# A change to a kernel

A Trainium2 kernel in raw Bass for eight cores. Each change is traced through the code before it is run; then its result is given, and at the end why.

## The inputs

From the reference program:

~~~python
D_MODEL = 1024
BATCH = 8
SEQ = 2048
DEPTH = 1
HEAD_DIM = 64
ATTN_GROUPS = ((128, 1), (512, 4), (2048, 16))
HEADS_PER_GROUP = 8
N_HEADS = HEADS_PER_GROUP * len(ATTN_GROUPS)
ATTN_WIDTH = N_HEADS * HEAD_DIM
ATTN_OUT = HEADS_PER_GROUP * HEAD_DIM
POOL_WINDOWS = (2, 4, 8, 16)
POOL_WIDTH = D_MODEL // 2
POOL_GROUP = POOL_WIDTH // len(POOL_WINDOWS)
D_FF = ((8 * D_MODEL // 3 + 255) // 256) * 256
ROPE_THETA = 10000.0
RMS_EPS = 1e-6
Q_BLOCK = 64
NEG_INF = -1e30
IN_SPLITS = (POOL_WIDTH, ATTN_WIDTH, ATTN_WIDTH, ATTN_WIDTH, D_MODEL, D_MODEL)
IN_WIDTH = sum(IN_SPLITS)
kernel_name = "hybrid_pool_dilated_attn_gated_encoder"
def setup_inputs(seed: int = 0) -> dict:
    key = jax.random.key(seed)
    ks = jax.random.split(key, 16)
    f32 = jnp.float32
    def w(k, shape, fan_in):
        return jax.random.normal(k, shape, f32) * (fan_in ** -0.5)
    def gain(k):
        return 1.0 + 0.05 * jax.random.normal(k, (DEPTH, D_MODEL), f32)
    return {
        "x": jax.random.normal(ks[0], (BATCH, SEQ, D_MODEL), f32),
        "norm_mix_pre": gain(ks[1]),
        "w_in": w(ks[2], (DEPTH, D_MODEL, IN_WIDTH), D_MODEL),
        "w_pool_grp": w(ks[3], (DEPTH, len(POOL_WINDOWS), POOL_GROUP, POOL_GROUP), POOL_GROUP),
        "pool_scale": 1.0 + 0.1 * jax.random.normal(ks[4], (DEPTH, POOL_WIDTH), f32),
        "w_pool_br": w(ks[5], (DEPTH, POOL_WIDTH, D_MODEL), POOL_WIDTH),
        "w_attn_br": w(ks[6], (DEPTH, ATTN_OUT, D_MODEL), ATTN_OUT),
        "w_out": w(ks[7], (DEPTH, D_MODEL, D_MODEL), D_MODEL),
        "norm_mix_post": gain(ks[8]),
        "norm_ffn_pre": gain(ks[9]),
        "w_ffn_gate": w(ks[10], (DEPTH, D_MODEL, D_FF), D_MODEL),
        "w_ffn_up": w(ks[11], (DEPTH, D_MODEL, D_FF), D_MODEL),
        "w_ffn_down": w(ks[12], (DEPTH, D_FF, D_MODEL), D_FF),
        "norm_ffn_post": gain(ks[13]),
    }
~~~

## The kernel

This version passes the check below. Parts that the changes do not touch are left out, as marked.

~~~python
import numpy as np
from contextlib import ExitStack
import concourse.bass as bass
import concourse.mybir as mybir
from concourse.bass_utils import run_bass_kernel_spmd
F32 = mybir.dt.float32
BF16 = mybir.dt.bfloat16
ALU = mybir.AluOpType
AF = mybir.ActivationFunctionType
S = 2048
D = 1024
NT = 16
DFF = 2816
NF = 22
EPS = 1e-6
POOL_R = (1, 2, 4, 8)
GROUP_DIL = (1, 4, 16)
ARENA_WORDS = 52900
_CACHE = {}
class Tracker:
    def __init__(self, nc, es):
        self.nc = nc
# ... lines 23 to 26 left out
        self.seen = {e: {} for e in self.q}
# ... lines 28 to 32 left out
    def _mk(self, name):
        self.sem[name] = self.es.enter_context(self.nc.semaphore(name))
        self.cnt[name] = 0
# ... lines 36 to 47 left out
    def _waits(self, eng, deps):
        need = {}
        for (s, v) in deps:
            if eng == "pe" and s == "pe":
                continue
            if s == "pe" and v > self.cnt["pe"]:
                raise AssertionError("wait on a future PE mark")
            if self.seen[eng].get(s, 0) < v:
                need[s] = max(need.get(s, 0), v)
        for s, v in need.items():
            self.seen[eng][s] = v
            sem = self.sem[s]
            self.log.append((eng, "wait", s, v))
            self.q[eng].append(lambda e, sem=sem, v=v: e.wait_ge(sem, v))
    def _record(self, tok, reads, writes):
        for r in reads:
            d = self.readers.setdefault(r, {})
            d[tok[0]] = max(d.get(tok[0], 0), tok[1])
        for w in writes:
            self.lastw[w] = tok
            self.readers[w] = {}
    def op(self, eng, fn, reads=(), writes=(), mark=True):
        psr = tuple(r for r in reads if isinstance(r, tuple) and r[0] == "ps")
        if psr:
            writes = tuple(writes) + psr
        self._waits(eng, self._deps(reads, writes))
        if mark:
            self.cnt[eng] += 1
            sem = self.sem[eng]
            self.q[eng].append(lambda e, fn=fn, sem=sem: fn(e).then_inc(sem, 1))
            tok = (eng, self.cnt[eng])
        else:
            self.q[eng].append(lambda e, fn=fn: fn(e))
            tok = (eng, self.cnt[eng] + 1)
        self.log.append((eng, "op", tok, mark))
        self._record(tok, reads, writes)
    def dma(self, qeng, key, fn, reads=(), writes=()):
# ... lines 85 to 88 left out
        sem = self.sem[key]
        self.q[qeng].append(lambda e, fn=fn, sem=sem: fn(e).then_inc(sem, 16))
        self.log.append((qeng, "dma", (key, self.cnt[key]), True))
        self._record((key, self.cnt[key]), reads, writes)
    def retoken(self, key, resources):
        for r in resources:
            self.lastw[r] = (key, self.cnt[key])
    def inherit(self, new, old):
        got = {}
        for o in old:
            t = self.lastw.get(o)
            for s, v in ([t] if t else []) + list(self.readers.get(o, {}).items()):
                got[s] = max(got.get(s, 0), v)
        for n in new:
            d = self.readers.setdefault(n, {})
            for s, v in got.items():
                d[s] = max(d.get(s, 0), v)
    def barrier(self):
        deps = [(s, c) for s, c in self.cnt.items() if c > 0]
        for eng in self.q:
            self._waits(eng, deps)
def build_program(dbg=None, stop_after=99):
    nc = bass.Bass("TRN2", target_bir_lowering=False)
    def din(name, shape):
        return nc.dram_tensor(name, list(shape), F32, kind="ExternalInput").ap()
# ... lines 114 to 124 left out
    c_cs = din("c_cs", (128, 4096))
    c_bf = din("c_bf", (128, 704))
    c_band = din("c_band", (128, 4608))
    c_icnt = din("c_icnt", (128, 1536))
    c_mask = din("c_mask", (128, 2560))
    y = nc.dram_tensor("y", [S, D], F32, kind="ExternalOutput").ap()
    dbg_out = {}
    if dbg:
        for name, shape in dbg.items():
            dbg_out[name] = nc.dram_tensor("dbg_" + name, list(shape), F32, kind="ExternalOutput").ap()
    with ExitStack() as es:
        arena = es.enter_context(nc.sbuf_tensor("arena", [128, ARENA_WORDS], F32))
        ps = es.enter_context(nc.psum_tensor("ps", [128, 4096], F32))
        tk = Tracker(nc, es)
        _CACHE['tk'] = tk
        def f32v(off, n):
            return arena[:, off:off + n]
        def bfv(off, nwords):
            return arena[:, off:off + nwords].bitcast(BF16)
        def bank(k, n=1):
            return ps[:, k * 512:(k + n) * 512]
        def MM(out, lhsT, rhs, start=True, stop=True, reads=(), writes=(), mark=False, shared=False):
            if shared:
                tk.op("pe", lambda e: e.matmul(out, lhsT=lhsT, rhs=rhs, start=start, stop=stop, skip_group_check=True),
                      reads, writes, mark)
            else:
                tk.op("pe", lambda e: e.matmul(out, lhsT=lhsT, rhs=rhs, start=start, stop=stop), reads, writes, mark)
        def TR(out, in_, reads=(), writes=(), mark=False):
            tk.op("pe", lambda e: e.transpose(out, in_, ident), reads, writes, mark)
        def ACT(out, in_, func, reads=(), writes=(), scale=None, accum_out=None):
            kw = {}
            if scale is not None:
                kw["scale"] = scale
            if accum_out is not None:
                kw["accum_out"] = accum_out
            tk.op("act", lambda e: e.activation(out=out, in_=in_, func=func, **kw), reads, writes)
        def TT(out, in0, in1, op, reads=(), writes=(), eng="dve"):
            tk.op(eng, lambda e: e.tensor_tensor(out=out, in0=in0, in1=in1, op=op), reads, writes)
        def STT(out, in0, scalar, in1, op0, op1, reads=(), writes=()):
            tk.op("dve", lambda e: e.scalar_tensor_tensor(out=out, in0=in0, scalar=scalar, in1=in1, op0=op0, op1=op1),
                  reads, writes)
        def TS(out, in0, s1, s2, op0, op1=None, reads=(), writes=()):
            if op1 is None:
                tk.op("dve", lambda e: e.tensor_scalar(out=out, in0=in0, scalar1=s1, scalar2=None, op0=op0), reads, writes)
            else:
                tk.op("dve", lambda e: e.tensor_scalar(out=out, in0=in0, scalar1=s1, scalar2=s2, op0=op0, op1=op1),
                      reads, writes)
        def VCOPY(out, in_, reads=(), writes=()):
            tk.op("dve", lambda e: e.tensor_copy(out=out, in_=in_), reads, writes)
        def RCP(out, in_, reads=(), writes=()):
            tk.op("dve", lambda e: e.reciprocal(out=out, in_=in_), reads, writes)
        def MEMSET(out, val, reads=(), writes=()):
            tk.op("dve", lambda e: e.memset(out, val), reads, writes)
        def DMA(qeng, key, out, in_, reads=(), writes=()):
            tk.dma(qeng, key, lambda e: e.dma_start(out=out, in_=in_), reads, writes)
        dump_n = [0]
        def DUMP(name, src, res):
            if name in dbg_out:
                tk.barrier()
                dst = dbg_out[name]
                DMA("pool", "c0", dst, src, reads=res, writes=("dbg" + name,))
                tk.barrier()
        O_HT = 0
        O_C1 = 8192
        O_SM = 13312
        A = 13824
        hT = bfv(O_HT, 8192).rearrange("p (c t) -> p c t", c=8)
        smbf = bfv(O_SM, 352)
        rotR = smbf[:, 0:128]
        ident = smbf[:, 128:256]
        mask3 = smbf[:, 256:640]
        onesb = smbf[:, 640:704]
        psc = f32v(O_SM + 352, 4)
        stat = f32v(O_SM + 360, 128)
        O_V = A + 8192
        O_QK = A + 20480
        O_WR = A + 28672
        O_WV = A + 32768
        O_CS = A + 34816
        oattnT = bfv(A, 4096).rearrange("p (j t) -> p j t", j=4)
        mixedT = bfv(A + 4096, 4096).rearrange("p (g t) -> p g t", g=4)
        stat_i = [0]
        epsb = stat[:, 120:121]
        MEMSET(epsb, EPS, writes=("epsb",))
        onesf = stat[:, 56:120]
        MEMSET(onesf, 1.0, writes=("onesf",))
        ACT(stat[:, 121:122], epsb, AF.Ln, reads=("epsb",), writes=("warm",))
        ACT(stat[:, 122:123], epsb, AF.Exp, reads=("epsb",), writes=("warm",))
        def rstd_act(src_ap, src_res, junk_ap, junk_res):
# ... lines 214 to 216 left out
            r = ("stat", k)
            tk.op("pool", lambda e: e.memset(st[:, 0:1], 0.0), (), (r,))
            ACT(junk_ap, src_ap, AF.Square, reads=src_res + (r,), writes=junk_res + (r,), accum_out=st[:, 0:1])
            tk.op("act", lambda e: e.activation(out=st[:, 1:2], in_=st[:, 0:1], func=AF.Ln, bias=epsb, scale=1.0 / D),
                  (r, "epsb"), (r,))
            ACT(st[:, 2:3], st[:, 1:2], AF.Exp, reads=(r,), writes=(r,), scale=-0.5)
            return st[:, 2:3], r
        g0 = f32v(O_C1, 1024)
        Wu = bfv(O_QK + 2048, 2048).rearrange("p (c f) -> p c f", c=8)
        band = bfv(O_QK + 4096, 2304).rearrange("p (g v e t) -> p g v e t", g=4, v=3, e=3)
        icnt = f32v(O_QK + 6400, 1536).rearrange("p (g v t) -> p g v t", g=4, v=3)
        wgrp = bfv(O_QK + 7936, 256).rearrange("p (g d) -> p g d", g=4)
        DMA("pool", "c0", smbf, c_bf, writes=("smbf",))
        DMA("pool", "c0", band.rearrange("p g v e t -> p (g v e t)"), c_band, writes=("C1b",))
        tk.retoken("c0", ("smbf", "C1b"))
        def late_consts():
            DMA("sp", "c2", g0, gains[0:1, :].partition_broadcast(128), writes=("C1g",))
        def late_consts2():
            DMA("sp", "c1", psc, pscale, writes=("psc",))
            DMA("sp", "c1", f32v(O_QK + 6400, 1536), c_icnt, writes=("C1i",))
            tk.retoken("c1", ("psc", "C1i"))
        DMA("pool", "w6", Wu, w_in[:, 0:512].rearrange("(c p) f -> p c f", p=128), writes=("Wu",))
        DMA("pool", "w7", wgrp, w_pgrp.rearrange("(g c) d -> c g d", c=128), writes=("wgrp",))
        wring = [bfv(O_WR + i * 512, 512).rearrange("p (c f) -> p c f", c=8) for i in range(8)]
        Wv = [bfv(O_WV + i * 1024, 1024).rearrange("p (c f) -> p c f", c=8) for i in range(2)]
        units = [(jp, g) for jp in range(4) for g in range(3)]
        def issue_qk(u):
            jp, g = units[u]
            fc = g * 4 + jp
            for m, off in enumerate((512, 2048)):
                s_ = (u % 4) * 2 + m
                DMA("pool", "w%d" % s_, wring[s_],
                    w_in[:, off + fc * 128: off + (fc + 1) * 128].rearrange("(c p) f -> p c f", p=128),
                    writes=(("wr", s_),))
        def issue_v(w):
            half, g = divmod(w, 3)
            c0 = 3584 + g * 512 + half * 256
            DMA("pool", "v%d" % (w % 2), Wv[w % 2], w_in[:, c0:c0 + 256].rearrange("(c p) f -> p c f", p=128),
                writes=(("Wv", w % 2),))
        xring = [f32v(O_V + 7168 + i * 1024, 1024) for i in range(3)]
        hbf = [bfv(O_V + 10240 + i * 512, 512) for i in range(3)]
        gb = [0]
        def gbank():
            k = gb[0] % 8
            gb[0] += 1
            return k
        def to_featmajor(i, src_bf, src_res, dstT):
            k = gbank()
            pb = bank(k).bitcast(BF16).rearrange("p (c t) -> p c t", c=8)
            for c in range(8):
                TR(pb[:, c, :], src_bf[:, c * 128:(c + 1) * 128], reads=src_res + ("smbf",), writes=(("ps", k),),
                   mark=(c == 7))
            ACT(dstT[:, :, i * 128:(i + 1) * 128], pb, AF.Copy, reads=(("ps", k),), writes=(("hT", i),))
        u_tok = bfv(A, 4096).rearrange("p (i f) -> p i f", i=16)
        p1st = {}
        def p1_s1(i):
            sl = i % 3
            DMA("sp", "x%d" % sl, xring[sl], x[i * 128:(i + 1) * 128, :], writes=(("xr", sl),))
            hb = hbf[i % 3]
            p1st[i] = rstd_act(xring[sl], (("xr", sl),), hb, (("hbf", i % 3),))
        def p1_s2(i):
            sl = i % 3
            hb = hbf[i % 3]
            rs, rr = p1st.pop(i)
            STT(hb, xring[sl], rs, g0, ALU.mult, ALU.mult, reads=(("xr", sl), rr, "C1g"), writes=(("hbf", i % 3),))
        def p1_s3(i):
            hb = hbf[i % 3]
            k = i % 4
            pb = bank(k).bitcast(BF16).rearrange("p (c t) -> p c t", c=8)
            for c in range(8):
                TR(pb[:, c, :], hb[:, c * 128:(c + 1) * 128], reads=(("hbf", i % 3), "smbf"), writes=(("ps", k),),
                   mark=(c == 7))
        def p1_s4(i):
            k = i % 4
            pb = bank(k).bitcast(BF16).rearrange("p (c t) -> p c t", c=8)
            if i % 2 == 0:
                ACT(hT[:, :, i * 128:(i + 1) * 128], pb, AF.Copy, reads=(("ps", k),), writes=(("hT", i),))
            else:
                VCOPY(hT[:, :, i * 128:(i + 1) * 128], pb, reads=(("ps", k),), writes=(("hT", i),))
        def p1_s5(i):
            k = 4 + i % 4
            for c in range(8):
                MM(bank(k), hT[:, c, i * 128:(i + 1) * 128], Wu[:, c, :], start=(c == 0), stop=(c == 7),
                   reads=(("hT", i), "Wu"), writes=(("ps", k),), mark=(c == 7))
        def p1_s6(i):
            k = 4 + i % 4
            VCOPY(u_tok[:, i, :], bank(k), reads=(("ps", k),), writes=(("u", i),))
        for t in range(NT + 5):
            for stg, fn in enumerate((p1_s1, p1_s2, p1_s3, p1_s4, p1_s5, p1_s6)):
                if 0 <= t - stg < NT:
                    fn(t - stg)
                if t == 0 and stg == 0:
                    late_consts()
                if t == 2 and stg == 0:
                    late_consts2()
        HT_ALL = tuple(("hT", i) for i in range(NT))
        DUMP("hT", hT[:, 0, :], HT_ALL)
        def _rest():
            grpT = bfv(O_V + 3072, 4096).rearrange("p (g t) -> p g t", g=4)
            masks = bfv(O_C1, 1280)
            qs = [bfv(O_C1 + 1280 + i * 256, 256) for i in range(3)]
            den = [f32v(O_C1 + 2048 + i * 512, 512) for i in range(2)]
            PT = [bfv(O_C1 + 3072 + i * 256, 256) for i in range(6)]
            cosT = f32v(O_CS, 2048)
            sinT = f32v(O_CS + 2048, 2048)
            QT = [bfv(O_QK + s_ * 2048, 1024) for s_ in range(4)]
            KT = [bfv(O_QK + s_ * 2048 + 1024, 1024) for s_ in range(4)]
            Vf = [bfv(O_V + s_ * 3072, 3072) for s_ in range(4)]
            Vn = [v_.rearrange("p (n j x) -> p n j x", n=NT, j=2) for v_ in Vf]
            issue_qk(0)
            issue_v(0)
            tk.inherit(("C1m", ("qs", 0), ("qs", 1), ("qs", 2)), ("C1g",))
            DMA("pool", "c4", f32v(O_CS, 4096), c_cs, writes=("cs",))
            DMA("pool", "c0", masks, c_mask, writes=("C1m",))
            issue_v(1)
            for u in range(1, 4):
                issue_qk(u)
            def vones(s_):
                tk.op("pool", lambda e, o_=Vn[s_][:, :, :, 64:128]: e.memset(o_, 1.0), (), (("Vone", s_),))
            vones(0)
            pbanks = [[6, 7, 2, 3, 4, 5]]
            pb_i = [0]
            qs_i = [0]
            pendR = []
            gring = wring
            def issue_gates(dc):
                for i_, off in enumerate((5120, 6144)):
                    s_ = (2 * dc + i_) % 8
                    DMA("pool", "w%d" % s_, gring[s_],
                        w_in[:, off + dc * 128: off + (dc + 1) * 128].rearrange("(c p) f -> p c f", p=128),
                        writes=(("wr", s_),))
            clock = [0.0]
            def flush_R(lag=0.0):
                while pendR and pendR[0][5] + lag <= clock[0]:
                    k, q_, dst, res, src, _ = pendR.pop(0)
                    MM(bank(k), rotR, qs[q_], start=False, stop=True, reads=(("qs", q_), "smbf"), writes=(("ps", k),),
                       mark=True, shared=True)
                    ACT(dst, src, AF.Copy, reads=(("ps", k),), writes=(res,))
            def pbank():
                k = pbanks[0][pb_i[0] % len(pbanks[0])]
                pb_i[0] += 1
                while any(p_[0] == k for p_ in pendR):
                    clock[0] = max(clock[0], pendR[0][5])
                    flush_R()
                return k
            def qk_step(u, m, tb, after=None):
                jp, g = units[u]
                slot = u % 4
                buf = (QT, KT)[m][slot]
                k = pbank()
                s_ = slot * 2 + m
                for c in range(8):
                    MM(bank(k), wring[s_][:, c, :], hT[:, c, tb * 512:(tb + 1) * 512], start=(c == 0), stop=(c == 7),
                       reads=(("wr", s_),) + HT_ALL[4 * tb:4 * tb + 4], writes=(("ps", k),), mark=(c == 7))
                    if c < 7:
                        yield 1.0
                q_ = qs_i[0] % 3
                qs_i[0] += 1
                tsl = slice(tb * 512, (tb + 1) * 512)
                TT(qs[q_], bank(k), sinT[:, tsl], ALU.mult, reads=(("ps", k), "cs"), writes=(("qs", q_),))
                TT(bank(k), bank(k), cosT[:, tsl], ALU.mult, reads=("cs",), writes=(("ps", k),))
                if m == 1 and g == 0:
                    dst, src = buf[:, tsl], bank(k)
                elif m == 1 and g == 1:
                    dst = buf.rearrange("p (c l) -> p c l", c=4)[:, :, tb * 128:(tb + 1) * 128]
                    src = bank(k).rearrange("p (l c) -> p c l", c=4)
                else:
                    dst = buf.rearrange("p (c b a) -> p c b a", c=4, b=4)[:, :, :, tb * 32:(tb + 1) * 32]
                    src = bank(k).rearrange("p (a b c) -> p c b a", b=4, c=4)
                made[("u", u)] = made.get(("u", u), 0) + 1
                pendR.append((k, q_, dst, ("QK", slot, m, tb), src, clock[0]))
                if m == 1 and tb == 3:
                    if u + 4 < 12:
                        issue_qk(u + 4)
                    else:
                        issue_gates(u - 8)
                yield 1.0
# ... lines 394 to 421 left out
            def u_steps(u):
                return [lambda m=m, tb=tb: qk_step(u, m, tb) for m in range(2) for tb in range(4)]
            def w_steps(w):
                return [lambda n2=n2: v_step(w, n2) for n2 in range(8)]
            HOLD = {0: 2, 1: 1}
            made = {}
            def need(key, i):
                while made.get(key, 0) < 8:
                    assert run(1.0, lambda: pick(i))
            RLAG = 11.0
# ... lines 432 to 471 left out
            def pool_grp(g, tb):
                k = pool_bank()
                MM(bank(k), wgrp[:, g, :], grpT[:, g, tb * 512:(tb + 1) * 512],
                   reads=tuple(("grp", g, 4 * tb + j) for j in range(4)) + ("wgrp",), writes=(("ps", k),), mark=True)
                TS(mixedT[:, g, tb * 512:(tb + 1) * 512], bank(k), psc[:, g:g + 1], None, ALU.mult,
                   reads=(("ps", k), "psc"), writes=(("mixT", g, tb),))
            pl_i = [0]
            def pool_bank():
                k = pl_i[0] % 2
                pl_i[0] += 1
                return k
            pq = [(g, tb) for g in range(4) for tb in range(4)]
            pro = w_steps(0) + u_steps(0)
            for i in range(18):
                if i < 16:
                    pool_band(*pq[i])
                    run(8.0, lambda: pro.pop(0) if pro else None)
                if i >= 2:
                    pool_grp(*pq[i - 2])
            run(1000.0, lambda: pro.pop(0) if pro else None)
            clock[0] += 100.0
            flush_R()
            MIX_ALL = tuple(("mixT", g, tb) for g in range(4) for tb in range(4))
            u_old = tuple(("u", i) for i in range(NT))
            p1_old = (tuple(("grp", g, i) for g in range(4) for i in range(NT)) + tuple(("xr", i) for i in range(3)) +
                      tuple(("hbf", i) for i in range(3)))
            c_old = ("Wu", "C1b", "C1i", "wgrp")
            tk.inherit(tuple(("PT", i) for i in range(6)), ("C1g",))
            tk.inherit(tuple(("Vone", s_) for s_ in (1, 2, 3)), p1_old)
            tk.inherit(tuple(("QK", s_, m, tb) for s_ in (1, 2, 3) for m in range(2) for tb in range(4)), c_old)
            tk.inherit(tuple(("oat", j, hh) for j in range(4) for hh in range(2)), u_old)
            for s_ in (1, 2, 3):
                vones(s_)
            pbanks[0] = [5, 6, 7]
            sbanks = [4]
            def qwin(g, n):
                if g == 0:
                    return min(max(8 * n - 4, 0), 112)
                return min(max(32 * (n % 4) - 16, 0), 64)
            groups = []
            for jp in range(4):
                for hh in range(2):
                    for g in range(3):
                        gt = 4 if g == 2 else 2
                        for b in range(NT // gt):
                            groups.append((jp, hh, g, list(range(b * gt, (b + 1) * gt))))
            NG = len(groups)
            sc_i = [0]
            pt_i = [0]
            live = {}
            def emit_S(i):
                jp, hh, g, tl = groups[i]
                slot = (jp * 3 + g) % 4
                pr = slice(hh * 64, (hh + 1) * 64)
                k = sbanks[sc_i[0] % len(sbanks)]
                sc_i[0] += 1
                W = 512 // len(tl)
                qk = tuple(("QK", slot, m, tb) for m in range(2) for tb in range(4))
                need(("u", jp * 3 + g), i)
                if any(p_[3] in qk for p_ in pendR):
                    flush_R(-1000.0)
                Qv = QT[slot].rearrange("p (c b a) -> p c b a", c=4, b=4)
                for m, n in enumerate(tl):
                    o_ = bank(k)[:, m * W:(m + 1) * W]
                    if g == 0:
                        a0 = qwin(0, n)
                        r_ = Qv[pr, :, :, a0:a0 + 16]
                        o_ = o_.rearrange("p (c b a) -> p c b a", c=4, b=4)
                    elif g == 1:
                        a0 = qwin(1, n)
                        r_ = Qv[pr, n // 4, :, a0:a0 + 64]
                        o_ = o_.rearrange("p (b a) -> p b a", b=4)
                    else:
                        r_ = Qv[pr, n // 4, n % 4, :]
                    MM(o_, KT[slot][pr, n * 128:(n + 1) * 128], r_, reads=qk, writes=(("ps", k),), mark=(m == len(tl) - 1))
                p_ = pt_i[0] % 6
                pt_i[0] += 1
                assert p_ not in live.values()
                live[i] = p_
                ACT(PT[p_], bank(k), AF.Exp, reads=(("ps", k),), writes=(("PT", p_),), scale=0.125)
                if g == 2:
                    m0 = 2048
                else:
                    nt = NT if g == 0 else 4
                    m0 = g * 1024 + (0 if tl[0] % nt == 0 else (512 if tl[-1] % nt == nt - 1 else 256))
                TT(PT[p_], PT[p_], masks[:, m0:m0 + 512], ALU.mult, reads=(("PT", p_), "C1m"), writes=(("PT", p_),))
            dn_i = [0]
            def emit_norm(jp, hh, c):
                orow = slice(64 * hh, 64 * hh + 64)
                drow = slice(64 - 64 * hh, 128 - 64 * hh)
                d_ = dn_i[0] % 2
                dn_i[0] += 1
                ACT(den[d_][orow, :], bank(c)[drow, :], AF.Ln, reads=(("ps", c),), writes=(("den", d_),))
                ACT(den[d_][orow, :], den[d_][orow, :], AF.Exp, reads=(("den", d_),), writes=(("den", d_),), scale=-1.0)
                TT(oattnT[orow, jp, :].rearrange("p (a b c) -> p c b a", b=4, c=4)[:, c, :, :],
                   bank(c)[orow, :].rearrange("p (b a) -> p b a", b=4),
                   den[d_][orow, :].rearrange("p (b a) -> p b a", b=4), ALU.mult,
                   reads=(("ps", c), ("den", d_)), writes=(("oat", jp, hh),))
            def emit_PV(i):
                jp, hh, g, tl = groups[i]
                w = (jp // 2) * 3 + g
                s_ = w % 4
                need(("w", w), i)
                p_ = live.pop(i)
                W = 512 // len(tl)
                for m, n in enumerate(tl):
                    lh = Vf[s_][:, (n * 2 + jp % 2) * 192 + hh * 64:(n * 2 + jp % 2) * 192 + hh * 64 + 128]
                    rd = (("PT", p_), ("V", s_, n // 2), ("Vone", s_))
                    lastm = (m == len(tl) - 1)
                    if g == 0:
                        a0 = qwin(0, n)
                        for c in range(4):
                            MM(bank(c).rearrange("p (b a) -> p b a", b=4)[:, :, a0:a0 + 16], lh,
                               PT[p_][:, m * W + c * 64:m * W + (c + 1) * 64].rearrange("p (b a) -> p b a", b=4),
                               start=(n == 0), stop=False, reads=rd, writes=(("ps", c),), mark=(lastm and c == 3), shared=True)
                    elif g == 1:
                        a0 = qwin(1, n)
                        c = n // 4
                        MM(bank(c).rearrange("p (b a) -> p b a", b=4)[:, :, a0:a0 + 64], lh,
                           PT[p_][:, m * W:(m + 1) * W].rearrange("p (b a) -> p b a", b=4),
                           start=False, stop=False, reads=rd, writes=(("ps", c),), mark=lastm, shared=True)
                    else:
                        c = n // 4
                        MM(bank(c)[:, (n % 4) * 128:(n % 4 + 1) * 128], lh, PT[p_][:, m * W:(m + 1) * W],
                           start=False, stop=lastm, reads=rd, writes=(("ps", c),), mark=lastm, shared=True)
                if g == 2:
                    emit_norm(jp, hh, tl[0] // 4)
            jobs = []
            def add(steps, rel, due):
                for n_, s_ in enumerate(steps):
                    jobs.append([rel, due, len(jobs), s_])
            add(w_steps(1), 0, 6)
            add(u_steps(1), 0, 5)
            add(w_steps(2), 0, 14)
            add(u_steps(2), 0, 13)
            for u in range(3, 12):
                jp, g = units[u]
                free = (jp - 1) * 40 + {0: -1, 1: 28, 2: 36}[g]
                add(u_steps(u), max(free, 0), jp * 40 + 8 * g - 3)
            add(w_steps(3), 0, 78)
            add(w_steps(4), 69, 87)
            add(w_steps(5), 77, 95)
            def pick(i):
                av = [j_ for j_ in todo if j_[0] <= i]
                if not av:
                    return None
                todo.remove(av[0])
                return av[0][3]
            NSG = 14
# ... lines 621 to 624 left out
            def gslot(n):
                return n if n < NSG else (n - NSG) % 8
# ... lines 627 to 649 left out
            def pace(i):
                if i < 14:
                    return 18.4
                best = 1e9
                if i >= NG:
                    return 2.0
                for r in [r_ for r_ in rels if r_ > i] + [NG]:
                    best = min(best, 8.0 * sum(1 for j_ in todo if j_[0] < r) / (r - i))
                return max(best, 2.0)
            Wpb = bfv(O_WV, 2048).rearrange("p (g d) -> p g d", g=4)
            Wab = bfv(O_QK, 2048).rearrange("p (j d) -> p j d", j=4)
            pv_at = {}
            for i in range(NG):
                extra = HOLD.get(i % 20, 0) if i >= 20 else 0
                pv_at.setdefault(min(i + 1 + extra, NG), []).append(i)
            emit_S(0)
            for i in range(NG + 1):
                if i + 1 < NG and len(sbanks) > 1:
                    emit_S(i + 1)
                goal = clock[0] + pace(i)
# ... lines 670 to 672 left out
                if cur[0] is None and not todo:
                    clock[0] = goal + 10.0
                    flush_R()
                    sbanks = [4, 5, 6]
                if i + 1 < NG and (len(sbanks) == 1 or i + 1 not in live):
                    emit_S(i + 1)
                for q_ in pv_at.get(i, ()):
                    emit_PV(q_)
                if i == 122:
                    tk.inherit(("Wpb",), (("Wv", 0), ("Wv", 1)))
                    DMA("pool", "w8", Wpb, w_pbr.rearrange("(g c) d -> c g d", c=128), writes=("Wpb",))
                    tk.inherit(("Wab",), tuple(("QK", 0, m, tb) for m in range(2) for tb in range(4)))
                    DMA("pool", "w9", Wab, w_abr.rearrange("(j p) d -> p j d", p=128), writes=("Wab",))
            DUMP("oattnT", oattnT[0:64, 0, :], (("oat", 0, 0),))
            yield
            msumT = bfv(O_V, 8192).rearrange("p (c t) -> p c t", c=8)
            Wout = bfv(O_V + 8192, 4096).rearrange("p (c d) -> p c d", c=8)
            tt_ = [f32v(O_QK + 2048 + i * 512, 512) for i in range(4)]
            v_old = tuple(("V", s_, n2) for s_ in range(4) for n2 in range(8)) + tuple(("Vone", s_) for s_ in range(4))
            tk.inherit(tuple(("ms", dc, tb) for dc in range(8) for tb in range(4)), v_old)
            tk.inherit(tuple(("tt", i) for i in range(4)), tuple(("QK", 1, m, tb) for m in range(2) for tb in range(4)))
            tk.inherit(tuple(("C1g", j) for j in range(3)),
                       ("C1m",) + tuple(("qs", i) for i in range(3)) + tuple(("den", i) for i in range(2)) +
                       tuple(("PT", i) for i in range(6)))
            for j in range(3):
                DMA("sp", "c1", f32v(O_C1 + j * 1024, 1024), gains[j + 1:j + 2, :].partition_broadcast(128), writes=(("C1g", j),))
            tk.retoken("c1", tuple(("C1g", j) for j in range(3)))
            pbanks[0] = [4, 5, 6, 7]
            ab_i = [0]
            LOOK = 4
# ... lines 703 to 705 left out
            for idx in range(32):
# ... lines 707 to 716 left out
                while g_done[0] < min(2 * idx + 2 + LOOK, 64):
                    for _ in g_step(g_done[0], True):
                        pass
                kA, kB = [2 * (ab_i[0] % 2), 2 * (ab_i[0] % 2) + 1]
                ab_i[0] += 1
                for j in range(4):
                    MM(bank(kB), Wab[:, j, dc * 128:(dc + 1) * 128], oattnT[:, j, tsl], start=(j == 0),
                       stop=(j == 3), reads=("Wab", ("oat", j, 0), ("oat", j, 1)), writes=(("ps", kB),),
                       mark=(j == 3))
                for g in range(4):
                    MM(bank(kA), Wpb[:, g, dc * 128:(dc + 1) * 128], mixedT[:, g, tsl], start=(g == 0), stop=(g == 3),
                       reads=("Wpb", ("mixT", g, tb)), writes=(("ps", kA),), mark=(g == 3))
                for o_, kk in ((0, kA), (1, kB)):
                    n = 2 * idx + o_
                    s_ = gslot(n)
                    t_ = n % 4
                    if n in raw:
                        ACT(sg[s_], sg[s_], AF.Sigmoid, reads=(("sg", s_),), writes=(("sg", s_),))
                    TT(tt_[t_], bank(kk), sg[s_], ALU.mult, reads=(("ps", kk), ("sg", s_)), writes=(("tt", t_),))
                TT(msumT[:, dc, tsl], tt_[(2 * idx) % 4], tt_[(2 * idx + 1) % 4], ALU.add,
                   reads=(("tt", (2 * idx) % 4), ("tt", (2 * idx + 1) % 4)), writes=(("ms", dc, tb),))
            DUMP("msumT", msumT[:, 0, :], tuple(("ms", 0, tb) for tb in range(4)))
            yield
            tk.barrier()
            xring2 = [f32v(A + i * 1024, 1024) for i in range(3)]
            tileA = [f32v(A + 3072 + i * 1024, 1024) for i in range(2)]
            tileB = [f32v(A + 22528 + i * 1024, 1024) for i in range(4)]
            hbf2 = [bfv(A + 5120 + i * 512, 512) for i in range(3)]
            g1 = f32v(O_C1, 1024)
            g2 = f32v(O_C1 + 1024, 1024)
            g3 = f32v(O_C1 + 2048, 1024)
            h2T = hT
            big_i = [0]
            tl_i = [0]
# ... lines 751 to 771 left out
                DMA("sp", "ys%d" % (i % 4), y[i * 128:(i + 1) * 128, :], tileB[tb_], reads=(("tB", tb_),),
                    writes=(("y", i),))
            def p4_s3(i):
                d_ = p4[i]
                tb_ = d_["tb"]
                hb = hbf2[i % 3]
                d_["rs2"], d_["rr2"] = rstd_act(tileB[tb_], (("tB", tb_),), hb, (("hbf", i % 3),))
            def p4_s4(i):
                d_ = p4[i]
                tb_ = d_["tb"]
                hb = hbf2[i % 3]
                STT(hb, tileB[tb_], d_["rs2"], g2, ALU.mult, ALU.mult, reads=(("tB", tb_), d_["rr2"], ("C1g", 1)),
                    writes=(("hbf", i % 3),))
# ... lines 785 to 868 left out
                DMA("sp", "ys%d" % (i % 2), y[i * 128:(i + 1) * 128, :], tile3[tb_], reads=(("tile", tb_),),
                    writes=(("y", i),))
# ... lines 871 to 887 left out
        def _(e):
            for f_ in tk.q["pe"]:
                f_(e)
        @block.scalar
        def _(e):
            for f_ in tk.q["act"]:
                f_(e)
        @block.vector
        def _(e):
            for f_ in tk.q["dve"]:
                f_(e)
        @block.gpsimd
        def _(e):
            for f_ in tk.q["pool"]:
                f_(e)
        @block.sync
        def _(e):
            for f_ in tk.q["sp"]:
                f_(e)
    return nc
def _constants():
# ... lines 909 to 932 left out
    band = np.zeros((128, 4, 3, 3, 128), f32)
    icnt = np.zeros((128, 4, 3, 128), f32)
    for g, r in enumerate(POOL_R):
        for v, i in enumerate((0, 1, NT - 1)):
            T = 128 * i + np.arange(128)
# ... lines 938 to 948 left out
    def m0(off):
        return (np.abs(ii - (16 * (a16 + off) + 4 * b4 + c4)) <= 64).astype(f32).reshape(128, 256)
    def m1(off):
        a64 = np.arange(64)[None, None, :]
        return (np.abs(ii[:, 0] - (4 * (a64 + off) + b4[:, 0].reshape(1, 4, 1))) <= 64).astype(f32).reshape(128, 256)
# ... lines 954 to 957 left out
def _get_nc():
    if "nc" not in _CACHE:
        _CACHE["nc"] = build_program()
    return _CACHE["nc"]
# ... lines 962 to 986 left out
def kernel(**inputs):
    nc = _get_nc()
    in_maps = make_in_maps(inputs, 8)
    res = run_bass_kernel_spmd(nc, in_maps, core_ids=list(range(8)))
    out = np.stack([np.asarray(r["y"], dtype=np.float32) for r in res.results], axis=0)
    return out
~~~

## The check

Each version is built for the chip and then run in the instruction-level simulator with its race detector on. The run must end, and the outputs must be finite and agree with the reference within bounds. A version can fail by a data race, a semaphore race, a deadlock, NaN or inf, wrong values, a read of memory that it has not written, or a refusal by the build. The simulator fills memory that was never written with NaN and refuses most reads of bytes that still belong to an earlier tile.

## Change 1, to the kernel above

~~~diff
--- before.py
+++ after.py
@@ -128,6 +128,7 @@
     c_icnt = din("c_icnt", (128, 1536))
     c_mask = din("c_mask", (128, 2560))
     y = nc.dram_tensor("y", [S, D], F32, kind="ExternalOutput").ap()
+    mx_dram = nc.dram_tensor("mx_dram", [128, 8192], BF16, kind="Internal").ap()
     dbg_out = {}
     if dbg:
         for name, shape in dbg.items():
@@ -196,13 +197,13 @@
         onesb = smbf[:, 640:704]
         psc = f32v(O_SM + 352, 4)
         stat = f32v(O_SM + 360, 128)
-        O_V = A + 8192
-        O_QK = A + 20480
+        O_V = A + 4096
+        O_QK = A + 16384
         O_WR = A + 28672
         O_WV = A + 32768
         O_CS = A + 34816
         oattnT = bfv(A, 4096).rearrange("p (j t) -> p j t", j=4)
-        mixedT = bfv(A + 4096, 4096).rearrange("p (g t) -> p g t", g=4)
+        mixedT = bfv(O_QK + 6144, 4096).rearrange("p (g t) -> p g t", g=4)
         stat_i = [0]
         epsb = stat[:, 120:121]
         MEMSET(epsb, EPS, writes=("epsb",))
@@ -222,10 +223,10 @@
             ACT(st[:, 2:3], st[:, 1:2], AF.Exp, reads=(r,), writes=(r,), scale=-0.5)
             return st[:, 2:3], r
         g0 = f32v(O_C1, 1024)
-        Wu = bfv(O_QK + 2048, 2048).rearrange("p (c f) -> p c f", c=8)
-        band = bfv(O_QK + 4096, 2304).rearrange("p (g v e t) -> p g v e t", g=4, v=3, e=3)
-        icnt = f32v(O_QK + 6400, 1536).rearrange("p (g v t) -> p g v t", g=4, v=3)
-        wgrp = bfv(O_QK + 7936, 256).rearrange("p (g d) -> p g d", g=4)
+        Wu = bfv(O_WR + 2048, 2048).rearrange("p (c f) -> p c f", c=8)
+        band = bfv(O_QK + 3072, 2304).rearrange("p (g v e t) -> p g v e t", g=4, v=3, e=3)
+        icnt = f32v(O_QK + 10240, 1536).rearrange("p (g v t) -> p g v t", g=4, v=3)
+        wgrp = bfv(O_QK + 5376, 256).rearrange("p (g d) -> p g d", g=4)
         DMA("pool", "c0", smbf, c_bf, writes=("smbf",))
         DMA("pool", "c0", band.rearrange("p g v e t -> p (g v e t)"), c_band, writes=("C1b",))
         tk.retoken("c0", ("smbf", "C1b"))
@@ -233,7 +234,7 @@
             DMA("sp", "c2", g0, gains[0:1, :].partition_broadcast(128), writes=("C1g",))
         def late_consts2():
             DMA("sp", "c1", psc, pscale, writes=("psc",))
-            DMA("sp", "c1", f32v(O_QK + 6400, 1536), c_icnt, writes=("C1i",))
+            DMA("sp", "c1", f32v(O_QK + 10240, 1536), c_icnt, writes=("C1i",))
             tk.retoken("c1", ("psc", "C1i"))
         DMA("pool", "w6", Wu, w_in[:, 0:512].rearrange("(c p) f -> p c f", p=128), writes=("Wu",))
         DMA("pool", "w7", wgrp, w_pgrp.rearrange("(g c) d -> c g d", c=128), writes=("wgrp",))
@@ -253,7 +254,7 @@
             c0 = 3584 + g * 512 + half * 256
             DMA("pool", "v%d" % (w % 2), Wv[w % 2], w_in[:, c0:c0 + 256].rearrange("(c p) f -> p c f", p=128),
                 writes=(("Wv", w % 2),))
-        xring = [f32v(O_V + 7168 + i * 1024, 1024) for i in range(3)]
+        xring = [f32v(O_V + 3072 + i * 1024, 1024) for i in range(3)]
         hbf = [bfv(O_V + 10240 + i * 512, 512) for i in range(3)]
         gb = [0]
         def gbank():
@@ -312,19 +313,20 @@
         HT_ALL = tuple(("hT", i) for i in range(NT))
         DUMP("hT", hT[:, 0, :], HT_ALL)
         def _rest():
-            grpT = bfv(O_V + 3072, 4096).rearrange("p (g t) -> p g t", g=4)
+            grpT = bfv(O_V + 6144, 4096).rearrange("p (g t) -> p g t", g=4)
             masks = bfv(O_C1, 1280)
             qs = [bfv(O_C1 + 1280 + i * 256, 256) for i in range(3)]
             den = [f32v(O_C1 + 2048 + i * 512, 512) for i in range(2)]
             PT = [bfv(O_C1 + 3072 + i * 256, 256) for i in range(6)]
             cosT = f32v(O_CS, 2048)
             sinT = f32v(O_CS + 2048, 2048)
-            QT = [bfv(O_QK + s_ * 2048, 1024) for s_ in range(4)]
-            KT = [bfv(O_QK + s_ * 2048 + 1024, 1024) for s_ in range(4)]
+            QT = [bfv(O_QK + s_ * 3072, 1024) for s_ in range(4)]
+            KT = [[bfv(O_QK + s_ * 3072 + 1024 + h_ * 1024, 1024) for h_ in range(2)] for s_ in range(4)]
             Vf = [bfv(O_V + s_ * 3072, 3072) for s_ in range(4)]
             Vn = [v_.rearrange("p (n j x) -> p n j x", n=NT, j=2) for v_ in Vf]
             issue_qk(0)
             issue_v(0)
+            tk.inherit(tuple(("wr", i) for i in range(4, 8)), ("Wu",))
             tk.inherit(("C1m", ("qs", 0), ("qs", 1), ("qs", 2)), ("C1g",))
             DMA("pool", "c4", f32v(O_CS, 4096), c_cs, writes=("cs",))
             DMA("pool", "c0", masks, c_mask, writes=("C1m",))
@@ -332,8 +334,17 @@
             for u in range(1, 4):
                 issue_qk(u)
             def vones(s_):
-                tk.op("pool", lambda e, o_=Vn[s_][:, :, :, 64:128]: e.memset(o_, 1.0), (), (("Vone", s_),))
+                tk.op("pool", lambda e, o_=Vn[s_][:, :, :, 64:128]: e.memset(o_, 1.0), (), (("Vone", s_), "pms"))
+            def kzero(s_):
+                for h_ in range(2):
+                    z = slice(64 - 64 * h_, 128 - 64 * h_)
+                    tk.op("pool", lambda e, o_=KT[s_][h_][z, :]: e.memset(o_, 0.0), (), (("Kz", s_), "pms"))
+            xr_old = tuple(("xr", i) for i in range(3))
+            p1_old = (tuple(("grp", g, i) for g in range(4) for i in range(NT)) + tuple(("hbf", i) for i in range(3)))
+            tk.inherit((("Vone", 1),), xr_old)
             vones(0)
+            kzero(0)
+            vones(1)
             pbanks = [[6, 7, 2, 3, 4, 5]]
             pb_i = [0]
             qs_i = [0]
@@ -348,10 +359,11 @@
             clock = [0.0]
             def flush_R(lag=0.0):
                 while pendR and pendR[0][5] + lag <= clock[0]:
-                    k, q_, dst, res, src, _ = pendR.pop(0)
+                    k, q_, outs, res, _, _ = pendR.pop(0)
                     MM(bank(k), rotR, qs[q_], start=False, stop=True, reads=(("qs", q_), "smbf"), writes=(("ps", k),),
                        mark=True, shared=True)
-                    ACT(dst, src, AF.Copy, reads=(("ps", k),), writes=(res,))
+                    for dst, src in outs:
+                        ACT(dst, src, AF.Copy, reads=(("ps", k), ("Kz", res[1])), writes=(res,))
             def pbank():
                 k = pbanks[0][pb_i[0] % len(pbanks[0])]
                 pb_i[0] += 1
@@ -362,7 +374,7 @@
             def qk_step(u, m, tb, after=None):
                 jp, g = units[u]
                 slot = u % 4
-                buf = (QT, KT)[m][slot]
+                buf = QT[slot] if m == 0 else KT[slot]
                 k = pbank()
                 s_ = slot * 2 + m
                 for c in range(8):
@@ -375,16 +387,20 @@
                 tsl = slice(tb * 512, (tb + 1) * 512)
                 TT(qs[q_], bank(k), sinT[:, tsl], ALU.mult, reads=(("ps", k), "cs"), writes=(("qs", q_),))
                 TT(bank(k), bank(k), cosT[:, tsl], ALU.mult, reads=("cs",), writes=(("ps", k),))
-                if m == 1 and g == 0:
-                    dst, src = buf[:, tsl], bank(k)
-                elif m == 1 and g == 1:
-                    dst = buf.rearrange("p (c l) -> p c l", c=4)[:, :, tb * 128:(tb + 1) * 128]
-                    src = bank(k).rearrange("p (l c) -> p c l", c=4)
-                else:
-                    dst = buf.rearrange("p (c b a) -> p c b a", c=4, b=4)[:, :, :, tb * 32:(tb + 1) * 32]
-                    src = bank(k).rearrange("p (a b c) -> p c b a", b=4, c=4)
+                outs = []
+                for h_ in range(2) if m == 1 else (None,):
+                    pr = slice(0, 128) if h_ is None else slice(64 * h_, 64 * h_ + 64)
+                    b_ = buf if h_ is None else buf[h_]
+                    if m == 1 and g == 0:
+                        outs.append((b_[pr, tsl], bank(k)[pr, :]))
+                    elif m == 1 and g == 1:
+                        outs.append((b_[pr, :].rearrange("p (c l) -> p c l", c=4)[:, :, tb * 128:(tb + 1) * 128],
+                                     bank(k)[pr, :].rearrange("p (l c) -> p c l", c=4)))
+                    else:
+                        outs.append((b_[pr, :].rearrange("p (c b a) -> p c b a", c=4, b=4)[:, :, :, tb * 32:(tb + 1) * 32],
+                                     bank(k)[pr, :].rearrange("p (a b c) -> p c b a", b=4, c=4)))
                 made[("u", u)] = made.get(("u", u), 0) + 1
-                pendR.append((k, q_, dst, ("QK", slot, m, tb), src, clock[0]))
+                pendR.append((k, q_, outs, ("QK", slot, m, tb), None, clock[0]))
                 if m == 1 and tb == 3:
                     if u + 4 < 12:
                         issue_qk(u + 4)
@@ -493,15 +509,16 @@
             flush_R()
             MIX_ALL = tuple(("mixT", g, tb) for g in range(4) for tb in range(4))
             u_old = tuple(("u", i) for i in range(NT))
-            p1_old = (tuple(("grp", g, i) for g in range(4) for i in range(NT)) + tuple(("xr", i) for i in range(3)) +
-                      tuple(("hbf", i) for i in range(3)))
-            c_old = ("Wu", "C1b", "C1i", "wgrp")
+            DMA("sp", "mx", mx_dram, mixedT.rearrange("p g t -> p (g t)"), reads=MIX_ALL, writes=("mxd",))
             tk.inherit(tuple(("PT", i) for i in range(6)), ("C1g",))
-            tk.inherit(tuple(("Vone", s_) for s_ in (1, 2, 3)), p1_old)
-            tk.inherit(tuple(("QK", s_, m, tb) for s_ in (1, 2, 3) for m in range(2) for tb in range(4)), c_old)
+            tk.inherit(tuple(("Vone", s_) for s_ in (2, 3)), p1_old)
+            for s_, old in ((1, ("C1b", "wgrp")), (2, MIX_ALL), (3, MIX_ALL + ("C1i",))):
+                tk.inherit((("Kz", s_),) + tuple(("QK", s_, m, tb) for m in range(2) for tb in range(4)), old)
             tk.inherit(tuple(("oat", j, hh) for j in range(4) for hh in range(2)), u_old)
             for s_ in (1, 2, 3):
-                vones(s_)
+                kzero(s_)
+                if s_ > 1:
+                    vones(s_)
             pbanks[0] = [5, 6, 7]
             sbanks = [4]
             def qwin(g, n):
@@ -522,7 +539,6 @@
             def emit_S(i):
                 jp, hh, g, tl = groups[i]
                 slot = (jp * 3 + g) % 4
-                pr = slice(hh * 64, (hh + 1) * 64)
                 k = sbanks[sc_i[0] % len(sbanks)]
                 sc_i[0] += 1
                 W = 512 // len(tl)
@@ -535,15 +551,15 @@
                     o_ = bank(k)[:, m * W:(m + 1) * W]
                     if g == 0:
                         a0 = qwin(0, n)
-                        r_ = Qv[pr, :, :, a0:a0 + 16]
+                        r_ = Qv[:, :, :, a0:a0 + 16]
                         o_ = o_.rearrange("p (c b a) -> p c b a", c=4, b=4)
                     elif g == 1:
                         a0 = qwin(1, n)
-                        r_ = Qv[pr, n // 4, :, a0:a0 + 64]
+                        r_ = Qv[:, n // 4, :, a0:a0 + 64]
                         o_ = o_.rearrange("p (b a) -> p b a", b=4)
                     else:
-                        r_ = Qv[pr, n // 4, n % 4, :]
-                    MM(o_, KT[slot][pr, n * 128:(n + 1) * 128], r_, reads=qk, writes=(("ps", k),), mark=(m == len(tl) - 1))
+                        r_ = Qv[:, n // 4, n % 4, :]
+                    MM(o_, KT[slot][hh][:, n * 128:(n + 1) * 128], r_, reads=qk + (("Kz", slot),), writes=(("ps", k),), mark=(m == len(tl) - 1))
                 p_ = pt_i[0] % 6
                 pt_i[0] += 1
                 assert p_ not in live.values()
@@ -561,11 +577,12 @@
                 drow = slice(64 - 64 * hh, 128 - 64 * hh)
                 d_ = dn_i[0] % 2
                 dn_i[0] += 1
-                ACT(den[d_][orow, :], bank(c)[drow, :], AF.Ln, reads=(("ps", c),), writes=(("den", d_),))
+                ACT(den[d_][orow, :].rearrange("p (a b) -> p a b", b=4),
+                    bank(c)[drow, :].rearrange("p (b a) -> p a b", b=4), AF.Ln, reads=(("ps", c),), writes=(("den", d_),))
                 ACT(den[d_][orow, :], den[d_][orow, :], AF.Exp, reads=(("den", d_),), writes=(("den", d_),), scale=-1.0)
-                TT(oattnT[orow, jp, :].rearrange("p (a b c) -> p c b a", b=4, c=4)[:, c, :, :],
-                   bank(c)[orow, :].rearrange("p (b a) -> p b a", b=4),
-                   den[d_][orow, :].rearrange("p (b a) -> p b a", b=4), ALU.mult,
+                TT(oattnT[orow, jp, :].rearrange("p (a b c) -> p c a b", b=4, c=4)[:, c, :, :],
+                   bank(c)[orow, :].rearrange("p (b a) -> p a b", b=4),
+                   den[d_][orow, :].rearrange("p (a b) -> p a b", b=4), ALU.mult,
                    reads=(("ps", c), ("den", d_)), writes=(("oat", jp, hh),))
             def emit_PV(i):
                 jp, hh, g, tl = groups[i]
@@ -600,9 +617,9 @@
             def add(steps, rel, due):
                 for n_, s_ in enumerate(steps):
                     jobs.append([rel, due, len(jobs), s_])
-            add(w_steps(1), 0, 6)
+            add(w_steps(1), 0, 4)
             add(u_steps(1), 0, 5)
-            add(w_steps(2), 0, 14)
+            add(w_steps(2), 0, 12)
             add(u_steps(2), 0, 13)
             for u in range(3, 12):
                 jp, g = units[u]
@@ -657,6 +674,7 @@
                     best = min(best, 8.0 * sum(1 for j_ in todo if j_[0] < r) / (r - i))
                 return max(best, 2.0)
             Wpb = bfv(O_WV, 2048).rearrange("p (g d) -> p g d", g=4)
+            mixedT2 = bfv(O_QK + 3072, 4096).rearrange("p (g t) -> p g t", g=4)
             Wab = bfv(O_QK, 2048).rearrange("p (j d) -> p j d", j=4)
             pv_at = {}
             for i in range(NG):
@@ -678,6 +696,14 @@
                     emit_S(i + 1)
                 for q_ in pv_at.get(i, ()):
                     emit_PV(q_)
+                if i == 148:
+                    tk.inherit(tuple(("mx2", g) for g in range(3)), tuple(("QK", 1, m, tb) for m in range(2) for tb in range(4)))
+                    for g in range(3):
+                        DMA("sp", "mx%d" % g, mixedT2[:, g, :], mx_dram[:, g * 2048:(g + 1) * 2048], reads=("mxd",),
+                            writes=(("mx2", g),))
+                if i == 156:
+                    tk.inherit((("mx2", 3),), tuple(("QK", 2, m, tb) for m in range(2) for tb in range(4)))
+                    DMA("sp", "mx3", mixedT2[:, 3, :], mx_dram[:, 6144:8192], reads=("mxd",), writes=(("mx2", 3),))
                 if i == 122:
                     tk.inherit(("Wpb",), (("Wv", 0), ("Wv", 1)))
                     DMA("pool", "w8", Wpb, w_pbr.rearrange("(g c) d -> c g d", c=128), writes=("Wpb",))
@@ -687,10 +713,10 @@
             yield
             msumT = bfv(O_V, 8192).rearrange("p (c t) -> p c t", c=8)
             Wout = bfv(O_V + 8192, 4096).rearrange("p (c d) -> p c d", c=8)
-            tt_ = [f32v(O_QK + 2048 + i * 512, 512) for i in range(4)]
+            tt_ = [f32v(O_QK + 7168 + i * 512, 512) for i in range(4)]
             v_old = tuple(("V", s_, n2) for s_ in range(4) for n2 in range(8)) + tuple(("Vone", s_) for s_ in range(4))
             tk.inherit(tuple(("ms", dc, tb) for dc in range(8) for tb in range(4)), v_old)
-            tk.inherit(tuple(("tt", i) for i in range(4)), tuple(("QK", 1, m, tb) for m in range(2) for tb in range(4)))
+            tk.inherit(tuple(("tt", i) for i in range(4)), tuple(("QK", 2, m, tb) for m in range(2) for tb in range(4)))
             tk.inherit(tuple(("C1g", j) for j in range(3)),
                        ("C1m",) + tuple(("qs", i) for i in range(3)) + tuple(("den", i) for i in range(2)) +
                        tuple(("PT", i) for i in range(6)))
@@ -724,8 +750,8 @@
                        stop=(j == 3), reads=("Wab", ("oat", j, 0), ("oat", j, 1)), writes=(("ps", kB),),
                        mark=(j == 3))
                 for g in range(4):
-                    MM(bank(kA), Wpb[:, g, dc * 128:(dc + 1) * 128], mixedT[:, g, tsl], start=(g == 0), stop=(g == 3),
-                       reads=("Wpb", ("mixT", g, tb)), writes=(("ps", kA),), mark=(g == 3))
+                    MM(bank(kA), Wpb[:, g, dc * 128:(dc + 1) * 128], mixedT2[:, g, tsl], start=(g == 0), stop=(g == 3),
+                       reads=("Wpb", ("mx2", g)), writes=(("ps", kA),), mark=(g == 3))
                 for o_, kk in ((0, kA), (1, kB)):
                     n = 2 * idx + o_
                     s_ = gslot(n)
@@ -739,9 +765,9 @@
             yield
             tk.barrier()
             xring2 = [f32v(A + i * 1024, 1024) for i in range(3)]
-            tileA = [f32v(A + 3072 + i * 1024, 1024) for i in range(2)]
+            tileA = [f32v(A + 16384 + i * 1024, 1024) for i in range(2)]
             tileB = [f32v(A + 22528 + i * 1024, 1024) for i in range(4)]
-            hbf2 = [bfv(A + 5120 + i * 512, 512) for i in range(3)]
+            hbf2 = [bfv(A + 18432 + i * 512, 512) for i in range(3)]
             g1 = f32v(O_C1, 1024)
             g2 = f32v(O_C1 + 1024, 1024)
             g3 = f32v(O_C1 + 2048, 1024)
~~~

### Trace

1. Hunks in order.
- `mx_dram`: internal DRAM, [128, 8192] BF16.
- `O_V` becomes A+4096, `O_QK` becomes A+16384; `mixedT` moves to O_QK+6144.
- `Wu` to O_WR+2048, `band` to O_QK+3072, `icnt` to O_QK+10240, `wgrp` to O_QK+5376.
- `xring` to O_V+3072, `grpT` to O_V+6144. `KT` becomes two buffers per slot, slot stride 3072.
- `("wr", 4..7)` inherits `Wu`; `kzero`, the resource `"pms"`, an early `vones(1)`.
- `flush_R` and `qk_step` carry a list `outs`.
- DMA `mx` spills `mixedT`; inherits are rewritten for slots 1 to 3.
- `emit_S` contracts 128 rows; `emit_norm` uses (a b) order.
- Due values of w 1 and w 2 change. Reloads `mx0..mx3` at i 148 and 156 fill `mixedT2`; `tt_` moves to O_QK+7168.
- The merge reads `mixedT2`; `tileA` and `hbf2` move to A+16384 and A+18432.

2. Address map, in words. A = 13824, O_V = 17920, O_QK = 30208, O_WR = 42496, O_WV = 46592, O_CS = 48640. V takes 4*3072 = 12288 and ends at 30208 = O_QK. QK takes 12288 and ends at 42496 = O_WR. O_CS + 4096 = 52736, under 52900. `u_tok` and `oattnT` end at 17920 = O_V.

3. Phase 1 overlaps. Relative to O_V: V slot 0 is 0..3072 (free), `xring` 3072..6144, `grpT` 6144..10240, `hbf` 10240..11776. Relative to O_QK: slot 0 is free to 3072, `band` 3072..5376, `wgrp` 5376..5632, `mixedT` 6144..10240, `icnt` 10240..11776. None overlap. `Wu` covers O_WR+2048..4096, exactly ring entries 4 to 7.

4. Can `issue_qk(2)` overwrite `Wu` while phase 1 matmuls read it? The inherit for `("wr", 4..7)` comes after `issue_qk(0)` (entries 0, 1) and before the loop that issues entries 2 to 7. `p1_s5` reads "Wu", so its last PE mark is a reader, and the Pool queue waits for it. PE reaches that mark without anything queued later on Pool, because the `rstd_act` memsets were queued earlier. Neither race nor cycle. Key "w6" is shared by `Wu` and entry 6; the new inherit carries `Wu`'s own token, so the earlier increment is complete first. "w7" is shared by `wgrp` and entry 7 as before; the `dma` lines that treat reuse are left out, and the change only delays the second DMA.

5. `vones(0)` and `kzero(0)` write V slot 0 and O_QK+1024..3072, both unused so far. `vones(1)` writes where `xring` lay; `tk.inherit((("Vone", 1),), xr_old)` precedes it and brings the ScalarE and VectorE readers. The Trainium skill says consecutive Pool instructions are no barrier between Q7 cores; here "pms" as a common write makes each of these memsets wait for the previous one, and each partition set is separate anyway.

6. Zero halves. For h_=0, `z` is 64..128; for h_=1 it is 0..64. `outs` copies rows 0..64 into `buf[0]` and 64..128 into `buf[1]`, so each KT buffer is fully written with no row shared. The score matmul thus takes KT[hh] with the other head's rows at 0 against all 128 rows of Q. Zero times stale NaN would give NaN: is Q whole? `qk` names all 8 entries (m, tb), and the m=0 copy covers all 128 rows, so Q is finite. The product is the old per-head score. `reads=qk + (("Kz", slot),)` orders the zeros. Reuse of a slot (units 1, 5, 9) rewrites only the K rows, so the zeros survive.

7. `pendR` tuple: index 0 is k, 3 the resource, 5 the clock, as `pbank` and `emit_S` use them. `res[1]` of ("QK", slot, m, tb) is the slot. For the K case two ScalarE copies write the same resource; the second waits for the first through its token, and the last token covers both. Both also claim ("ps", k) as a write, so the bank is not reused before the second one ends.

8. Transition after the pool phase. DMA `mx` reads MIX_ALL and is recorded before the inherits, so ("Kz", 2) and ("Kz", 3) inherit the (mx, 16) reader. Slot 1 (3072..6144) inherits C1b and wgrp; slot 2 (6144..9216) MIX_ALL; slot 3 (9216..12288) MIX_ALL and C1i. This matches step 3. The QK names inherit the same, which covers QT. V slots 2 and 3 held `grpT` and `hbf`; `p1_old` lists both. V slot 1 held only `xring`. Whether `v_step` names "Vone" is not printed; its write still follows a PE matmul queued after the PE readers of `grpT` and `hbf`, and the DVE and ACT users of `xring` lead into that chain too.

9. The spill itself: BF16 to BF16 on SP, no cast, a [128, 8192] block on both sides. Whether `_mk` is called for new keys "mx", "mx0".. lies in the left out lines of `__init__` or `dma`; no guess.

10. Reload timing. NG = 4*40 = 160. For jp=3, unit 9 (slot 1) is used by groups 120..127 and 140..147; unit 10 (slot 2) by 128..135 and 148..155; unit 11 (slot 3) by 136..139 and 156..159. At i=148 S up to 149 has been emitted, so 147 is past, and its matmuls are marked. Planes 0..2 go to O_QK+3072..6144, slot 1 exactly, inheriting all QK 1 readers. At i=156 plane 3 goes to 6144..7168, the QT of slot 2, inheriting QK 2. `reads=("mxd",)` makes each reload wait for the full count of `mx`, the ordering the Trainium skill requires of a DMA that reads what another wrote. Plane g comes from columns g*2048 on, the order of the spill. The PE matmuls that read Kz are the same ones that read QK.

11. `Wab` at O_QK..2048 lies in slot 0, whose last unit 8 ends at group 119, before i=122. `tt_` 7168..9216 is the KT pair of slot 2 and inherits QK 2; it ends at slot 3's start and misses `mixedT2`. The merge matmul reads ("mx2", g), written by these DMAs, for each g.

12. `emit_norm`: `den` now holds index a*4+b, from bank "(b a) -> p a b". The multiply reads bank as a, b and den as a, b, and writes oattnT at (a, b, c), position a*16+b*4+c, the same place as before. Exp over the flat row is order-free. Only one tensor input is PSUM, and the partition starts are unchanged.

13. Due values: w 1 now precedes u 1. The pacing before group 8 picks the 8 w steps and then the 8 u steps; `need` at group 8 for unit 1 returns once made is 8. V slot 1 and Wv 1 are ready then, so order changes but no wait closes on itself.

14. After the barrier: `xring2` A..3072, `msumT` A+4096..12288, `Wout` to 16384, `tileA` 16384..18432, `hbf2` to 19968, `tileB` 22528..26624. These are disjoint. The gate buffers `sg` and the feed-forward buffers are placed in left out lines; if one used an absolute address in moved territory it would collide, but nothing printed shows that.

15. Weighing. No fault appears in the printed lines. The riskiest new access is the Pool zeroing and QK writes over `mixedT` while `mx` still reads it; it is closed by `tk.inherit((("Kz", s_),) + tuple(("QK", s_, m, tb) ...), old)` placed after the spill. What remains is the unseen placement of `sg` and the later buffers. The forecast is a pass.

Verdict before the run: it passes the check (chance of passing: 82 in 100).

### Result

The version passed the check. It also gave the right result on a Trainium2 chip.

## Why change 1 passed

A near version failed with a data race:

~~~text
RaceCondition: Serialization hazard (Pool instruction with Q7 core 4 writing SBUF partitions 64-79 then Pool instruction with Q7 core 0 writing SBUF partitions 64-79): the earlier instruction is Pool instruction #37 and engine Pool is only synchronized with Pool instructions through #24 when the current instruction issues; two Q7 cores both reading, or both writing, the same 16 SBUF partitions at the same time can corrupt data and hang the Pool engine (seen on trn2 hardware). Make the Pool engine wait for the earlier instruction's completion before it issues the current one.
Earlier instruction:
[cut]
~~~

From that version to this one (the hunks that bear on the fault; 5 others are left out):

~~~diff
--- before.py
+++ after.py
@@ -335,11 +335,15 @@
                 issue_qk(u)
             def vones(s_):
-                tk.op("pool", lambda e, o_=Vn[s_][:, :, :, 64:128]: e.memset(o_, 1.0), (), (("Vone", s_),))
+                tk.op("pool", lambda e, o_=Vn[s_][:, :, :, 64:128]: e.memset(o_, 1.0), (), (("Vone", s_), "pms"))
             def kzero(s_):
                 for h_ in range(2):
                     z = slice(64 - 64 * h_, 128 - 64 * h_)
-                    tk.op("pool", lambda e, o_=KT[s_][h_][z, :]: e.memset(o_, 0.0), (), (("Kz", s_),))
+                    tk.op("pool", lambda e, o_=KT[s_][h_][z, :]: e.memset(o_, 0.0), (), (("Kz", s_), "pms"))
+            xr_old = tuple(("xr", i) for i in range(3))
+            p1_old = (tuple(("grp", g, i) for g in range(4) for i in range(NT)) + tuple(("hbf", i) for i in range(3)))
+            tk.inherit((("Vone", 1),), xr_old)
             vones(0)
             kzero(0)
+            vones(1)
             pbanks = [[6, 7, 2, 3, 4, 5]]
             pb_i = [0]
~~~

The fragile place is the row of GpSimd memsets. `vones` writes all 128 partitions, so core 4 has partitions 64-79. `kzero` with `h_` = 0 takes `z` = 64..128; cores are counted from that start, so core 0 has partitions 64-79. Different bytes do not help, because the message forbids two Q7 cores both writing the same 16 partitions at once, and asks Pool to wait for the earlier completion.

The line that holds is the common write in `(("Vone", s_), "pms")` and `(("Kz", s_), "pms")`. `op` passes writes to `_deps` and then `_waits`; `_waits` skips only PE on PE, so Pool waits on its own semaphore. The body of `_deps` is not printed, but the clean run fits this.

The near version lacks "pms": "Vone" and "Kz" share no name, so no wait stood between them. Its message reports core 4 then core 0 on partitions 64-79, synchronized only through #24 while the earlier instruction is #37. The pair is likely `vones(0)` then the first memset of `kzero(0)`. The chain also separates `kzero(0)` from `vones(1)`, and the later `kzero` and `vones` calls, where the core shift returns.

The trace in hindsight. The forecast was right. Step 5 decided it by seeing that "pms" makes each memset wait. Its close, "each partition set is separate anyway", is false: `vones` covers 0..128, `kzero` covers 64..128 and then 0..64, and on partitions 64-79 the cores are 4 and 0. Step 15 then ranked the Pool zeroing and QK writes over `mixedT`, against the read by `mx`, as the riskiest access, and never returned to the overlap of Q7 cores between the memsets. Step 9 on new keys, step 13 on the order of picks, step 14 on `sg`, and step 8 on `v_step` rest on left-out lines. The result settles the doubts about the keys and about where the `sg` and feed-forward buffers lie.

To carry over. When a change adds GpSimd memsets that start at partition 64 beside ones that start at 0, count the Q7 cores from each start and look for a wait on Pool's own completion, even where the bytes differ.
